# A change to a kernel

A Trainium2 kernel in raw Bass. Each change is traced through the code before it is run; then its result is given, and at the end why.

## The inputs

From the reference program:

~~~python
D_MODEL = 1024
BATCH = 1
SEQ = 512
DEPTH = 2
DEC_BATCH = 8
DEC_SEQ = 16
PAST_LEN = 1024
CHUNK = 64
N_HEADS = 16
HEAD_DIM = D_MODEL // N_HEADS
SB_BLOCK = 128
POOL_WINDOWS = (2, 4, 8, 16)
N_POOL_GROUPS = len(POOL_WINDOWS)
POOL_GROUP = D_MODEL // N_POOL_GROUPS
POOL_MAX = max(POOL_WINDOWS)
D_FF = ((8 * D_MODEL // 3 + 255) // 256) * 256
PLE_DIM = 256
N_POOL = (DEPTH + 1) // 2
N_SB = DEPTH // 2
ALPHA = (2.0 * DEPTH) ** 0.25
BETA = (8.0 * DEPTH) ** -0.25
LN_EPS = 1e-5
SB_SCALE = 1.0 / math.sqrt(HEAD_DIM)
kernel_name = "streaming_pool_stickbreak_hybrid"
_drawn_inputs = setup_inputs
def setup_inputs(seed: int = 0) -> dict:
    key = jax.random.key(seed)
    ks = jax.random.split(key, 20)
    nrm = jax.random.normal
    f32 = jnp.float32
    return {
        "x_prompt": nrm(ks[0], (BATCH, SEQ, D_MODEL), f32),
        "x_sample": nrm(ks[1], (DEC_BATCH, DEC_SEQ, D_MODEL), f32),
        "cache_k": nrm(ks[2], (N_SB, DEC_BATCH, PAST_LEN, N_HEADS, HEAD_DIM), f32),
        "cache_v": nrm(ks[3], (N_SB, DEC_BATCH, PAST_LEN, N_HEADS, HEAD_DIM), f32),
        "state_pool": nrm(ks[4], (N_POOL, DEC_BATCH, POOL_MAX - 1, D_MODEL), f32),
        "p_prompt": nrm(ks[5], (DEPTH, BATCH, SEQ, PLE_DIM), f32),
        "p_sample": nrm(ks[6], (DEPTH, DEC_BATCH, DEC_SEQ, PLE_DIM), f32),
        "ln_g": 1.0 + 0.02 * nrm(ks[7], (DEPTH, 4, D_MODEL), f32),
        "ln_b": 0.02 * nrm(ks[8], (DEPTH, 4, D_MODEL), f32),
        "ffn_w1": nrm(ks[9], (DEPTH, 2, D_MODEL, D_FF), f32) * D_MODEL ** -0.5,
        "ffn_w3": nrm(ks[10], (DEPTH, 2, D_MODEL, D_FF), f32) * D_MODEL ** -0.5,
        "ffn_w2": nrm(ks[11], (DEPTH, 2, D_FF, D_MODEL), f32) * (D_FF ** -0.5 * BETA),
        "pool_w": nrm(ks[12], (N_POOL, N_POOL_GROUPS, POOL_GROUP, POOL_GROUP), f32) * (POOL_GROUP ** -0.5 * BETA),
        "pool_scale": 1.0 + 0.02 * nrm(ks[13], (N_POOL, D_MODEL), f32),
        "sb_w_in": nrm(ks[14], (N_SB, D_MODEL, 3 * D_MODEL), f32) * D_MODEL ** -0.5,
        "sb_w_out": nrm(ks[15], (N_SB, D_MODEL, D_MODEL), f32) * (D_MODEL ** -0.5 * BETA),
        "ple_w_gate": nrm(ks[16], (DEPTH, D_MODEL, D_MODEL), f32) * D_MODEL ** -0.5,
        "ple_b_gate": 0.02 * nrm(ks[17], (DEPTH, D_MODEL), f32),
        "ple_w_proj": nrm(ks[18], (DEPTH, PLE_DIM, D_MODEL), f32) * (PLE_DIM ** -0.5 * BETA),
    }
def setup_inputs(seed=0):
    import zlib
    import numpy as np
    out = dict(_drawn_inputs(seed))
    spreads = {}
    factors = {'pool_scale': 23.673, 'ple_b_gate': 27.28}
    for name, (base, spread) in spreads.items():
        noise = np.random.default_rng([zlib.crc32(name.encode()), seed]).standard_normal(out[name].shape)
        drawn = base * np.exp(spread * noise) if base else spread * noise
        out[name] = __import__('jax').numpy.asarray(drawn.astype(out[name].dtype))
    for name, factor in factors.items():
        out[name] = (out[name] * factor).astype(out[name].dtype)
    return out
~~~

## The kernel

This version passes the check below. Parts that the changes do not touch are left out, as marked.

~~~python
from contextlib import ExitStack
import concourse.bass as bass
from concourse import mybir
P = 128
D_MODEL = 1024
SEQ = 512
DEPTH = 2
DEC_BATCH = 8
DEC_SEQ = 16
PAST = 1024
HEADS = 16
# ... lines 12 to 18 stand in the diff
EPS = 1e-5
SCALE = HEAD_DIM ** -0.5
MASKED = -(2.0 ** 99)
TOKENS = SEQ + DEC_BATCH * DEC_SEQ
TILES = TOKENS // P
PROMPT_TILES = SEQ // P
HALF = TOKENS // 2
DC = D_MODEL // P
FC = D_FF // P
FH = FC // 2
PAIRS = HEADS // 2
# ... lines 30 to 37 left out
UNITS = [("p", 0, 0), ("p", 1, 0), ("p", 0, 1), ("s", 0), ("p", 1, 1), ("s", 1), ("p", 0, 2), ("s", 2), ("p", 1, 2),
# ... lines 39 to 49 left out
class Stage:
    def __init__(self, kind, chunks=(0, 0), what="", layer=0, n=0, half=0, pairs=0, then=""):
        self.kind, self.chunks, self.what, self.layer = kind, chunks, what, layer
        self.n, self.half, self.pairs, self.then = n, half, pairs, then
        self.base = {}
        self.landed = 0
        self.after = None
def plan_stages():
    stages = []
    def add(kind, chunks=(0, 0), **more):
# ... lines 60 to 68 stand in the diff
        pool = layer % 2 == 0
        last = layer == DEPTH - 1
        ffn(layer, 0)
        add("norm", what="norm", layer=layer, n=0, then="window" if pool else "split")
        if pool:
            add("tile", (2, 2), what="pool", layer=layer, half=0)
        else:
            add("attention", (SLOT, SLOT), layer=layer)
            add("tile", (DC, DC), what="out", layer=layer, half=0)
# ... lines 78 to 84 stand in the diff
        st.base = {k: value.get(k, 0) for k in NAMES}
        for k, v in increments(st).items():
            value[k] = value.get(k, 0) + v
    for st, nxt in zip(stages, stages[1:] + [None]):
        after = [s for s in stages[stages.index(st) + 1:] if s.chunks[0]]
        st.after = after[0].chunks if after else None
    return stages
def after(engine, semaphore, value):
    if value:
        engine.wait_ge(semaphore, value)
def adds_late(st):
    return st.what == "norm" and st.n == 1
NAMES = ["w", "gate_full", "up_full", "act_done", "prod_done", "h_hi", "h_lo", "acc_full", "evac_act", "evac_dve",
# ... lines 98 to 110 stand in the diff
            n["res_step"] = 2 * DC
        return n
# ... lines 113 to 119 stand in the diff
            n.update(xt_full=TILES, x_hi=TILES, x_lo=TILES)
        return n
    if st.kind == "ple":
        return {"pt_full": 2, "pt_hi": 2, "pt_lo": 2}
    if st.kind == "attention":
        return {"w": 2 * PAIRS, "x_hi": DC, "x_lo": DC}
    raise ValueError(st.kind)
def streaming_trunk(nc, x_prompt, x_sample, cache_k, cache_v, state_pool, p_prompt, p_sample, ln_g, ln_b, ffn_w1,
# ... lines 128 to 130 left out
    stages = plan_stages()
    attention = next(s for s in stages if s.kind == "attention")
    norms = [s for s in stages if s.kind == "norm" and s.what == "norm"]
    with ExitStack() as ctx:
        def sb(name, shape, dt=F32):
            return ctx.enter_context(nc.sbuf_tensor(name, shape, dt))
        def sem(name):
            return ctx.enter_context(nc.semaphore(name))
        x = sb("x", [P, TILES, D_MODEL])
        y_t = sb("y_t", [P, DC, TOKENS])
# ... lines 141 to 154 left out
        std = sb("std", [P, TILES])
        rstd = sb("rstd", [P, TILES])
        shift = sb("shift", [P, TILES])
        gate_b = sb("gate_b", [P, DEPTH, DC])
        scale_p = sb("scale_p", [P, DC])
        at_xt = ctx.enter_context(nc.sbuf_tensor("region_xt", [P, 2 * DC * TOKENS], F32))
        at_gb = ctx.enter_context(nc.sbuf_tensor("region_gb", [P, 2 * D_MODEL], F32))
        arena_bytes = 76320
        at_arena = ctx.enter_context(nc.sbuf_tensor("region_arena", [P, arena_bytes // 4], F32))
        sizes = {at_xt.name: 8 * DC * TOKENS, at_gb.name: 8 * D_MODEL, at_arena.name: arena_bytes}
        used = {}
        def place(where, name, shape, dt=F32, at=None):
# ... lines 167 to 172 left out
            base = nc.lookup_mls(where.name).memorylocations[0].addr
            return nc.alloc_sbuf_tensor_at(name, shape, dt, offset=base + start)
        xt_hi = place(at_xt, "xt_hi", [P, DC, TOKENS], F32R)
        xt_lo = place(at_xt, "xt_lo", [P, DC, TOKENS], F32R)
# ... lines 177 to 185 left out
        h_hi = place(at_arena, "h_hi", [P, FH, TOKENS], F32R)
        h_lo = place(at_arena, "h_lo", [P, FH, TOKENS], F32R)
        p_tok = place(at_arena, "p_tok", [P, TILES, PLE])
        p_hi = place(at_arena, "p_hi", [P, PLE // P, TOKENS], F32R)
        p_lo = place(at_arena, "p_lo", [P, PLE // P, TOKENS], F32R)
# ... lines 191 to 204 left out
        o_t = y_t
        ps = ctx.enter_context(nc.psum_tensor("ps", [P, 8, 512], F32))
# ... lines 207 to 209 left out
        small_loaded = sem("small_loaded")
        w_loaded = [sem("w_loaded0"), sem("w_loaded1")]
        w_hi_done = sem("w_hi_done")
        w_split = sem("w_split")
        gate_full = sem("gate_full")
        up_full = sem("up_full")
        act_done = sem("act_done")
        prod_done = sem("prod_done")
        h_hi_done = sem("h_hi_done")
        h_lo_done = sem("h_lo_done")
        acc_full = sem("acc_full")
        evac_act = sem("evac_act")
        evac_dve = sem("evac_dve")
        yt_full = sem("yt_full")
# ... lines 224 to 228 left out
        scaled = sem("scaled")
        x_norm = sem("x_norm")
        res_step = sem("res_step")
        xt_full = sem("xt_full")
        x_hi_done = sem("x_hi_done")
        x_lo_done = sem("x_lo_done")
        gb_loaded = sem("gb_loaded")
# ... lines 236 to 241 left out
        pt_lo_done = sem("pt_lo_done")
# ... lines 243 to 262 left out
        ot_dve = sem("ot_dve")
        kv_stored = sem("kv_stored")
        pool_stored = sem("pool_stored")
        y_stored = sem("y_stored")
# ... lines 267 to 278 stand in the diff
            if st.kind == "tile" and st.what == "out":
                w = sb_w_out[0].rearrange("(c p) f -> p c f", p=P)
                return [(0, DC, w[:, :, bass.ds(i * 2 * P + s * P, P)])]
# ... lines 282 to 284 left out
            w = sb_w_in[0].rearrange("(c p) (m f) -> p c m f", p=P, m=3)
            col = bass.ds(i * P, P)
            if s == 0:
# ... lines 288 to 294 stand in the diff
        for st in stages:
            if st.chunks[0]:
                st.landed = landed
# ... lines 298 to 303 left out
        def attend_pool(pool, st):
# ... lines 305 to 310 left out
            with pool.Fori(0, PAIRS) as i:
                col = bass.ds(i * P, P)
                pool.wait_ge(aux_free[0], AUX[0] * i + 5)
                pool.wait_ge(aux_free[1], AUX[1] * i + 5)
                pool.dma_start(k_out[:, :, col], k_tok[:, 0:PROMPT_TILES, :]).then_inc(kv_stored, 16)
                pool.dma_start(ks_out[:, col], k_tok[:, PROMPT_TILES, :]).then_inc(kv_stored, 16)
                pool.dma_start(v_out[:, :, col], v_tok[:, 0:PROMPT_TILES, :]).then_inc(kv_stored, 16)
                pool.dma_start(vs_out[:, col], v_tok[:, PROMPT_TILES, :]).then_inc(kv_stored, 16)
        def cols_of(u):
            return PART_COLS[UNITS[u][2]] if UNITS[u][0] == "p" else 512
        def attend(pe, st, products, moving):
# ... lines 322 to 329 left out
            def project(i, parts):
                aux_wait(i, 0)
                aux_wait(i, 1)
                for n, (s, chunks) in enumerate(parts):
                    for half in range(2):
                        ins = products(s, chunks, moving(xt_hi), moving(xt_lo), (6, 7), first=(n == 0),
                                       last=(n == len(parts) - 1), only=(half,))
# ... lines 337 to 362 left out
            def pair_of_heads(i, begun, last):
                def cached_keys(su):
                    slot = su % 2
# ... lines 366 to 380 left out
                def scores(u):
# ... lines 382 to 384 left out
                    if UNITS[u][0] == "p":
# ... lines 386 to 388 left out
                        first = True
                        for kb, at, mask in blocks:
# ... lines 391 to 394 left out
                            first = False
# ... lines 396 to 424 left out
                def values(u):
# ... lines 426 to 444 left out
                    else:
                        su = UNITS[u][1]
                        slot = su % 2
# ... lines 448 to 488 left out
        def _(sp):
# ... lines 490 to 500 left out
            def load_keys(i, su):
                slot = su % 2
# ... lines 503 to 509 left out
            def load_values(i, su):
                slot = su % 2
# ... lines 512 to 544 left out
        def _(pool):
# ... lines 546 to 563 left out
            def build_bands():
                nw = len(WINDOWS)
                steps = [0]
# ... lines 567 to 612 left out
            own = mask_f[:, 1, :].rearrange("p (b s) -> p b s", s=DEC_SEQ)
            link(pool.affine_select(out=own, in_=own, compare_op=ALU.is_ge, fill=MASKED, base=0,
                                    pattern=[[-DEC_SEQ, DEC_BATCH], [0, DEC_SEQ]], channel_multiplier=1))
            norm_index = 0
            for st in stages:
                b = st.base
# ... lines 619 to 625 stand in the diff
                    if norm_index < len(norms) and norms[norm_index].base["w"] <= attention.base["w"]:
                        load_gb(norms[norm_index])
                    elif norm_index < len(norms) and st.base["w"] > attention.base["w"]:
                        load_gb(norms[norm_index])
# ... lines 630 to 644 left out
                if st.kind == "attention":
                    attend_pool(pool, st)
                    pool.wait_ge(kv_stored, 64 * PAIRS)
                    pool.wait_ge(ot_dve, PAIRS)
# ... lines 649 to 651 left out
            pool.wait_ge(kv_stored, 64 * PAIRS)
            pool.wait_ge(y_stored, 32)
        @block.scalar
        def _(se):
            def cvt(st, n, s, landed_at):
                k = st.chunks[s]
                se.wait_ge(w_loaded[s], landed_at)
                se.activation(w_hi[:, s, 0:k, :], w_raw[:, s, 0:k, :], ACT.Copy).then_inc(w_hi_done, 1)
            def cvt_of(st, i, s):
                cvt(st, None, s, st.landed + block_loads(st) * (i + 1))
            def next_cvt(st, i, s, last):
                if not last:
                    cvt_of(st, i + 1, s)
                elif after_stage(st) is not None:
                    cvt_of(after_stage(st), 0, s)
            first = next(s for s in stages if s.chunks[0])
            for st in stages:
                b = st.base
                if st.kind == "norm":
                    for t in range(TILES + 3):
                        if t >= 3 and st.then != "none":
                            n = t - 3
                            bank = 4 + 2 * (n % 2)
# ... lines 675 to 677 left out
                            se.activation(hi, tile.rearrange("p (c t) -> p c t", t=P), ACT.Copy).then_inc(x_hi_done, 1)
                        if t < TILES and st.what == "norm":
                            se.wait_ge(stat_done, b["stat"] + t + 1)
                            se.activation(std[:, t:t + 1], mv[:, t, 1:2], ACT.Sqrt, bias=eps[:, 0:1]).then_inc(std_done, 1)
                            bank = 2 * (t % 2)
                            u = x[:, t, :] if adds_late(st) else ps[:, bank:bank + 2, :].rearrange("p b n -> p (b n)")
                            se.wait_ge(shift_done, b["x_hat"] + t + 1)
# ... lines 685 to 689 left out
                elif st.kind == "ple":
                    for c in range(PLE // P):
                        se.wait_ge(pt_full, b["pt_full"] + c + 1)
                        se.activation(p_hi[:, c, :], ps[:, 4 + 2 * c:6 + 2 * c, :].rearrange("p b n -> p (b n)")[:, 0:TOKENS],
                                      ACT.Copy).then_inc(pt_hi_done, 1)
# ... lines 695 to 733 stand in the diff
                            se.wait_ge(acc_full, b["acc_full"] + 2 * i + s + 1)
                            if st.half == 0:
                                src = ps[:, 4 + 2 * s:6 + 2 * s, 0:HALF]
                                dst = y_t[:, bass.ds(2 * i + s, 1), :].rearrange("p a (t n) -> p (a t) n", t=2)
                                if st.what == "pool":
                                    se.activation(dst, src, ACT.Copy, scale=scale_p[:, bass.ds(2 * i + s, 1)]).then_inc(evac_act, 1)
                                else:
                                    se.activation(dst, src, ACT.Copy, scale=0.5 if st.what == "down" else 1.0).then_inc(evac_act, 1)
                            next_cvt(st, i, s, last)
                    if st.what == "pool":
                        se.wait_ge(small_loaded, 32)
# ... lines 745 to 747 left out
                elif st.kind == "attention":
                    def aux(i, m, dst, scale=1.0, cols=512, tiled=False):
# ... lines 750 to 753 left out
                        se.activation(dst, src, ACT.Copy, scale=scale).then_inc(aux_free[0], 1)
                    def weights(i, u):
                        se.wait_ge(s_full, NU * i + u + 1)
                        if u >= 3:
                            se.wait_ge(pv_done, NU * i + u - 2)
# ... lines 759 to 764 stand in the diff
                                n = cols_of(u)
                                e = e_buf[:, u % 2, 0:n]
                                se.wait_ge(na_done, NU * i + u + 1)
                                se.activation(e, e, ACT.Exp).then_inc(el_done, 1)
                                se.wait_ge(el_done, 2 * (NU * i + u) + 1)
                                se.activation(e, e, ACT.Ln, bias=1.0).then_inc(el_done, 1)
# ... lines 771 to 788 left out
                            if u in CONVERT_AT and not last:
                                next_cvt(st, i, CONVERT_AT.index(u), last)
                            if u == NU - 1 and not last:
# ... lines 792 to 797 stand in the diff
                        se.activation(o_past[:, :, :], ps[:, 5, P:3 * P].rearrange("p (g n) -> p g n", g=2),
                                      ACT.Copy).then_inc(past_saved, 1)
                    se.preload_act_table_set("natural_log_exp_and_others")
                    aux(0, 0, q_t[:, 0:HALF], SCALE, HALF)
                    aux(0, 1, k_t[:, 0:HALF], 1.0, HALF)
                    pair_of_heads(0, False, False)
# ... lines 804 to 812 stand in the diff
        def _(ve):
            step = [0]
            def link(ins):
# ... lines 816 to 818 left out
            def cvt(n, s, k):
                ve.wait_ge(w_hi_done, n + 1)
                ve.tensor_tensor(w_lo[:, s, 0:k, :], w_raw[:, s, 0:k, :], w_hi[:, s, 0:k, :].bitcast(F32),
                                 ALU.subtract).then_inc(w_split, 1)
            def next_cvt(st, i, s, last):
                if not last:
                    cvt(st.base["w"] + 2 * i + s + 2, s, st.chunks[s])
                elif st.after is not None:
                    cvt(st.base["w"] + 2 * i + s + 2, s, st.after[s])
            def add_residual(done, c):
                y = y_t[:, bass.ds(c, 1), :]
                for n, part in enumerate((xt_hi, xt_lo)):
                    ve.scalar_tensor_tensor(y, part[:, bass.ds(c, 1), :].bitcast(F32), ALPHA, y,
                                            ALU.mult, ALU.add).then_inc(res_step, 1)
                    if n == 0:
                        ve.wait_ge(res_step, done + 1)
            first = next(s for s in stages if s.chunks[0])
# ... lines 836 to 838 left out
            for st in stages:
                b = st.base
                if st.kind == "norm":
                    def residual(t):
                        bank = 2 * (t % 2)
                        u = ps[:, bank:bank + 2, :].rearrange("p b n -> p (b n)")
                        ve.wait_ge(yt_full, b["yt_full"] + t + 1)
                        if adds_late(st):
                            ve.scalar_tensor_tensor(x[:, t, :], x[:, t, :], ALPHA, u, ALU.mult, ALU.add).then_inc(res_done, 1)
# ... lines 848 to 852 left out
                    def shift_of(t):
                        ve.wait_ge(std_done, b["std"] + t + 1)
                        link(ve.reciprocal(rstd[:, t:t + 1], std[:, t:t + 1]))
# ... lines 856 to 868 stand in the diff
                        ve.wait_ge(x_hi_done, b["x_hi"] + t + 1)
                        cols = slice(t * P, (t + 1) * P)
                        hi, lo = (xt_hi, xt_lo) if st.then == "split" else (h_hi, h_lo)
                        ve.tensor_tensor(lo[:, 0:DC, cols],
                                         ps[:, bank:bank + 2, :].rearrange("p b (c t) -> p (b c) t", t=P),
                                         hi[:, 0:DC, cols].bitcast(F32), ALU.subtract).then_inc(x_lo_done, 1)
                    if st.what == "norm" and stages[stages.index(st) - 1].kind == "tile" and st.n == 1 and st.layer == 0:
# ... lines 876 to 888 left out
                elif st.kind == "ple":
                    for c in range(PLE // P):
                        ve.wait_ge(pt_hi_done, b["pt_hi"] + c + 1)
                        ve.tensor_tensor(p_lo[:, c, :], ps[:, 4 + 2 * c:6 + 2 * c, :].rearrange("p b n -> p (b n)")[:, 0:TOKENS],
                                         p_hi[:, c, :].bitcast(F32), ALU.subtract).then_inc(pt_lo_done, 1)
                elif st.kind == "pair":
                    def pair(i, last):
                        next_cvt(st, i, 0, last)
                        ve.wait_ge(act_done, b["act_done"] + i + 1)
# ... lines 898 to 920 stand in the diff
                            if st.half == 1:
                                ve.wait_ge(acc_full, b["acc_full"] + 2 * i + s + 1)
                                dst = y_t[:, bass.ds(2 * i + s, 1), :].rearrange("p a (t n) -> p (a t) n", t=2)
                                ve.scalar_tensor_tensor(dst, ps[:, 4 + 2 * s:6 + 2 * s, 0:HALF], 0.5, dst,
                                                        ALU.mult, ALU.add).then_inc(evac_dve, 1)
                            next_cvt(st, i, s, last)
                            if st.half == 0 and st.what == "down":
                                ve.wait_ge(evac_act, b["evac_act"] + 2 * i + s + 1)
# ... lines 929 to 935 left out
                elif st.kind == "attention":
                    def aux(i, m, dst, scale=None, cols=512, tiled=False):
# ... lines 938 to 941 left out
                        if scale:
                            ve.tensor_scalar(dst, src, scale, None, ALU.mult).then_inc(aux_free[1], 1)
                        else:
                            ve.tensor_copy(dst, src).then_inc(aux_free[1], 1)
# ... lines 946 to 952 left out
                    def finish(i):
                        ve.wait_ge(ot_act, i + 1)
                        ve.wait_ge(past_full, i + 1)
                        for h in range(2):
                            rows = slice(HEAD_DIM * h, HEAD_DIM * (h + 1))
                            dst = o_t[rows, bass.ds(i, 1), SEQ:].rearrange("p a (b s) -> p (a b) s", s=DEC_SEQ)
                            past = ps[rows, 5, P:P + 2 * P].rearrange("p (b h s) -> p b h s", h=2, s=DEC_SEQ)[:, :, h, :]
                            ins = ve.tensor_tensor(dst, dst, past, ALU.add)
                        ins.then_inc(ot_dve, 1)
                    def pair_of_heads(i, begun, last):
# ... lines 963 to 975 left out
                        def softplus(u):
# ... lines 977 to 979 left out
                            dst = sp_p[:, UNITS[u][1], at:at + n]
# ... lines 981 to 988 left out
                        def suffix(u):
                            su = UNITS[u][1]
                            slot = su % 2
# ... lines 992 to 998 left out
                            ve.tensor_tensor_scan(s_sum[:, slot, ::-1], e_buf[:, u % 2, ::-1], relu_s[:, slot, ::-1], start,
                                                  ALU.add, ALU.add).then_inc(sp_done, 1)
                            ve.wait_ge(sp_done, NU * i + u + 1)
                            ve.tensor_tensor(relu_s[:, slot, :], ps[:, u % 4, :], s_sum[:, slot, :],
                                             ALU.subtract).then_inc(arg_done, 1)
# ... lines 1004 to 1031 left out
                    ve.wait_ge(q_blk_zero, 1)
                    evac_q(0)
                    aux(0, 1, k_t[:, HALF:], None, HALF)
                    pair_of_heads(0, False, False)
# ... lines 1036 to 1043 stand in the diff
                    for s in range(2):
                        next_cvt(st, PAIRS - 1, s, True)
        @block.tensor
        def _(pe):
            def products(s, chunks, x_hi, x_lo, bank, first=True, last=True, only=(0, 1)):
                n = len(chunks)
                for j, (cw, cx) in enumerate(chunks):
                    for w, xx in ((w_hi, x_hi), (w_hi, x_lo), (w_lo, x_hi)):
                        for half in only:
                            ins = pe.matmul(ps[:, bank[half], 0:HALF], w[:, s, cw, :],
                                            xx(cx, half), start=(first and j == 0 and w is w_hi and xx is x_hi),
                                            stop=(last and j == n - 1 and w is w_lo), skip_group_check=True)
                return ins
            def moving(t):
# ... lines 1058 to 1077 stand in the diff
                    for t in range(TILES + 2):
                        if t < TILES and st.what == "norm":
                            if t >= 2:
# ... lines 1081 to 1086 stand in the diff
                        if t >= 2 and st.then != "none":
                            n = t - 2
                            if early and n == TILES - 1:
# ... lines 1090 to 1096 stand in the diff
                                pe.wait_ge(x_loaded, 16 * TILES)
                            if n >= 2:
                                pe.wait_ge(x_lo_done, b["x_lo"] + n - 1)
# ... lines 1100 to 1102 left out
                            bank = 4 + 2 * (n % 2)
                            for c in range(DC):
# ... lines 1105 to 1114 left out
                                    ins = pe.matmul(out, state_t[:, chunk], band_state[0:DEC_BATCH * PREV, window, :],
                                                    start=False, stop=True, skip_group_check=True)
                                elif n:
                                    ins = pe.matmul(out[:, 0:PREV], x[96:P, n - 1, chunk], band_prev[96:P, window, 0:PREV],
# ... lines 1119 to 1126 stand in the diff
                    after(pe, evac_dve, b["evac_dve"])
                    after(pe, x_lo_done, b["x_lo"])
                    for c in range(PLE // P):
                        for t in range(TILES):
                            ins = pe.transpose(ps[:, 4 + 2 * c + t // 4, (t % 4) * P:(t % 4 + 1) * P],
                                               p_tok[:, t, c * P:(c + 1) * P], ident[:])
# ... lines 1133 to 1140 stand in the diff
                        pe.wait_ge(w_split, b["w"] + 2 * i + 1)
                        if begun:
                            pe.wait_ge(act_done, b["act_done"] + i)
                        gate_or_up(st, 0, only).then_inc(gate_full, 1)
                        pe.wait_ge(w_split, b["w"] + 2 * i + 2)
                        if begun:
                            pe.wait_ge(prod_done, b["prod_done"] + i)
                        gate_or_up(st, 1, only).then_inc(up_full, 1)
# ... lines 1149 to 1156 stand in the diff
                    free = evac_dve if st.half else evac_act
                    base = b["evac_dve"] if st.half else b["evac_act"]
                    after(pe, pt_lo_done, b["pt_lo"])
                    def tiles(i, begun):
                        for s in range(2):
                            if begun:
                                pe.wait_ge(free, base + 2 * i + s - 1)
                            pe.wait_ge(w_split, b["w"] + 2 * i + s + 1)
                            bank = (4 + 2 * s, 5 + 2 * s)
                            if st.what == "down" and not begun and s == 0:
                                pe.wait_ge(h_lo_done, b["h_lo"] - 1)
# ... lines 1168 to 1173 stand in the diff
                                ins = products(s, same(DC), moving(xt_hi), moving(xt_lo), bank)
                            else:
                                def of(t):
                                    return lambda c, half: t[:, bass.ds(2 * i + c, 1), half * HALF:(half + 1) * HALF]
# ... lines 1178 to 1207 left out
~~~

## The check

Each version is built for the chip and then run in the instruction-level simulator with its race detector on. The run must end, and the outputs must be finite and agree with the reference within bounds. A version can fail by a data race, a semaphore race, a deadlock, NaN or inf, wrong values, a read of memory that it has not written, or a refusal by the build. The simulator fills memory that was never written with NaN and refuses most reads of bytes that still belong to an earlier tile. The race detector takes semaphore waits and drains, with what follows from them, as order. Queue order serves between TensorE's matmuls and transposes, except in the row-tile case below; on another engine it does not order a compute instruction's write after an earlier compute instruction's read, whatever the distance. It also counts as data races, when nothing orders them, two engines on one PSUM bank and 32-partition quadrant, reads included; two matmuls from different row tiles of one tiling mode into one bank and quadrant; and two Pool instructions in which different Q7 cores both read or both write the same 16 partitions, the cores being counted from each operand's start partition. A wait on an engine's compute instruction covers its earlier compute instructions. Most reads of SBUF or PSUM bytes last written under another tensor's name are refused, padding included.

## Change 1, to the kernel above

~~~diff
--- before.py
+++ after.py
@@ -12,7 +12,7 @@
 HEAD_DIM = D_MODEL // HEADS
 WINDOWS = (2, 4, 8, 16)
 PREV = max(WINDOWS) - 1
-SCALED_BY_POOL = 4
+POOL_SCALES = (2, 3)
 D_FF = 2816
 PLE = 256
 ALPHA = (2.0 * DEPTH) ** 0.25
@@ -60,9 +60,9 @@
         stages.append(Stage(kind, chunks, **more))
     def ffn(layer, n):
         for half in range(2):
-            add("pair", (DC, DC), pairs=FH, what="ffn", layer=layer, n=n, half=half)
             if n == 1 and half == 1:
                 add("ple", layer=layer)
+            add("pair", (DC, DC), pairs=FH, what="ffn", layer=layer, n=n, half=half)
             add("tile", (FH, FH), what="down", layer=layer, n=n, half=half)
     add("norm", what="load", then="split", layer=0, n=0)
     for layer in range(DEPTH):
@@ -78,7 +78,7 @@
         add("norm", what="norm", layer=layer, n=1, then="split")
         ffn(layer, 1)
         add("norm", what="norm", layer=layer, n=2, then="split")
-        add("pair", (DC, PLE // P), pairs=DC, what="ple", layer=layer)
+        add("embed", (DC + PLE // P, DC + PLE // P), pairs=DC, layer=layer)
         add("norm", what="norm", layer=layer, n=3, then="none" if last else "split")
     value = {}
     for st in stages:
@@ -98,13 +98,11 @@
          "yt_full", "res_done", "stat", "std", "x_norm", "xt_full", "x_hi", "x_lo", "gb", "x_hat", "scaled", "res_step", "pt_full",
          "pt_hi", "pt_lo"]
 def increments(st):
-    if st.kind == "pair":
+    if st.kind in ("pair", "embed"):
         n = dict.fromkeys(["gate_full", "up_full", "act_done", "prod_done"], st.pairs)
-        if st.what == "ffn":
-            n.update(h_hi=st.pairs, h_lo=st.pairs)
-        else:
-            n.update(res_step=2 * DC)
-        return n | {"w": 2 * st.pairs}
+        if st.kind == "pair":
+            return n | {"w": 2 * st.pairs, "h_hi": st.pairs, "h_lo": st.pairs}
+        return n | {"w": DC, "res_step": 2 * DC}
     if st.kind == "tile":
         n = {"w": DC, "acc_full": DC, ("evac_dve" if st.half else "evac_act"): DC}
         if st.what == "down" and st.half == 0:
@@ -113,7 +111,7 @@
     if st.kind == "norm":
         n = {}
         if st.what == "norm":
-            n = dict.fromkeys(["yt_full", "stat", "std", "x_hat", "x_norm"], TILES) | {"gb": 32, "scaled": SCALED_BY_POOL}
+            n = dict.fromkeys(["yt_full", "stat", "std", "x_hat", "x_norm"], TILES) | {"gb": 32, "scaled": len(POOL_SCALES)}
             if adds_late(st):
                 n["res_done"] = TILES
         if st.then != "none":
@@ -267,12 +265,13 @@
         xp = x_prompt[0].rearrange("(t p) d -> p t d", p=P)
         xs = x_sample.rearrange("b s d -> (b s) d")
         def block_source(st, s, i):
-            if st.kind == "pair" and st.what == "ffn":
+            if st.kind == "pair":
                 w = (ffn_w1, ffn_w3)[s][st.layer, st.n].rearrange("(c p) f -> p c f", p=P)
                 return [(0, DC, w[:, :, bass.ds(i * P + st.half * FH * P, P)])]
-            if st.kind == "pair":
-                w = (ple_w_gate, ple_w_proj)[s][st.layer].rearrange("(c p) f -> p c f", p=P)
-                return [(0, st.chunks[s], w[:, :, bass.ds(i * P, P)])]
+            if st.kind == "embed":
+                gate, proj = (w[st.layer].rearrange("(c p) f -> p c f", p=P) for w in (ple_w_gate, ple_w_proj))
+                col = bass.ds(i * 2 * P + s * P, P)
+                return [(0, DC, gate[:, :, col]), (DC, PLE // P, proj[:, :, col])]
             if st.kind == "tile" and st.what == "down":
                 w = ffn_w2[st.layer, st.n].rearrange("(c p) f -> p c f", p=P)
                 return [(0, FH, w[:, st.half * FH:(st.half + 1) * FH, bass.ds(i * 2 * P + s * P, P)])]
@@ -288,7 +287,7 @@
                 return [(0, DC, w[:, :, 0, col]), (DC, 4, w[:, 0:4, 2, col])]
             return [(0, 4, w[:, 4:8, 2, col]), (4, DC, w[:, :, 1, col])]
         def block_loads(st):
-            return 32 if st.kind == "attention" else 16
+            return 32 if st.kind in ("attention", "embed") else 16
         def iterations(st):
             return st.pairs if st.kind == "pair" else PAIRS if st.kind == "attention" else DC // 2
         landed = 0
@@ -619,7 +618,7 @@
                 if st.kind == "norm" and st.what == "norm":
                     norm_index += 1
                     pool.wait_ge(gb_loaded, b["gb"] + 32)
-                    for t in range(SCALED_BY_POOL):
+                    for t in POOL_SCALES:
                         pool.wait_ge(x_hat_done, b["x_hat"] + t + 1)
                         pool.tensor_tensor(x[:, t, :], x[:, t, :], g_b[:, :], ALU.mult).then_inc(scaled, 1)
                     pool.wait_ge(x_norm, b["x_norm"] + TILES)
@@ -695,39 +694,40 @@
                 elif st.kind == "pair":
                     def pair(i, last):
                         se.wait_ge(gate_full, b["gate_full"] + i + 1)
-                        if st.what == "ple":
-                            se.wait_ge(prod_done, b["prod_done"] + i)
-                        elif not isinstance(i, int) or b["h_lo"] + i:
+                        if not isinstance(i, int) or b["h_lo"] + i:
                             se.wait_ge(h_lo_done, b["h_lo"] + i)
                         gate = ps[:, 0:2, 0:HALF]
                         dst = act[:, :].rearrange("p (t n) -> p t n", t=2)
-                        if st.what == "ffn":
-                            se.activation(dst, gate, ACT.Silu).then_inc(act_done, 1)
-                            next_cvt(st, i, 0, last)
-                        else:
-                            next_cvt(st, i, 0, last)
-                            se.activation(dst, gate, ACT.Sigmoid,
-                                          bias=gate_b[:, st.layer, bass.ds(i, 1)]).then_inc(act_done, 1)
-                        if st.what == "ffn":
-                            se.wait_ge(prod_done, b["prod_done"] + i + 1)
-                            se.activation(h_hi[:, bass.ds(i, 1), :], act[:, :].rearrange("p (a n) -> p a n", a=1),
-                                          ACT.Copy).then_inc(h_hi_done, 1)
+                        se.activation(dst, gate, ACT.Silu).then_inc(act_done, 1)
+                        next_cvt(st, i, 0, last)
+                        se.wait_ge(prod_done, b["prod_done"] + i + 1)
+                        se.activation(h_hi[:, bass.ds(i, 1), :], act[:, :].rearrange("p (a n) -> p a n", a=1),
+                                      ACT.Copy).then_inc(h_hi_done, 1)
                         se.wait_ge(up_full, b["up_full"] + i + 1)
                         next_cvt(st, i, 1, last)
-                    if st.what == "ffn" and b["prod_done"]:
-                        after(se, prod_done, b["prod_done"])
-                    if st.what == "ple":
-                        after(se, h_lo_done, b["h_lo"])
-                        se.wait_ge(small_loaded, 32)
-                    if st.what == "ffn":
-                        se.preload_act_table(ACT.Silu)
-                    else:
-                        se.preload_act_table(ACT.Sigmoid)
+                    after(se, prod_done, b["prod_done"])
+                    se.preload_act_table(ACT.Silu)
                     if not b["h_lo"]:
                         pair(0, False)
                     with se.Fori(0 if b["h_lo"] else 1, st.pairs - 1) as i:
                         pair(i, False)
                     pair(st.pairs - 1, True)
+                elif st.kind == "embed":
+                    def embed(i, last):
+                        for f in range(2):
+                            n = 2 * i + f
+                            se.wait_ge(gate_full, b["gate_full"] + n + 1)
+                            se.wait_ge(prod_done, b["prod_done"] + n)
+                            se.activation(act[:, :].rearrange("p (t n) -> p t n", t=2), ps[:, 0:2, 0:HALF], ACT.Sigmoid,
+                                          bias=gate_b[:, st.layer, bass.ds(n, 1)]).then_inc(act_done, 1)
+                            se.wait_ge(up_full, b["up_full"] + n + 1)
+                            next_cvt(st, i, f, last)
+                    after(se, h_lo_done, b["h_lo"])
+                    se.wait_ge(small_loaded, 32)
+                    se.preload_act_table(ACT.Sigmoid)
+                    with se.Fori(0, DC // 2 - 1) as i:
+                        embed(i, False)
+                    embed(DC // 2 - 1, True)
                 elif st.kind == "tile":
                     def tiles(i, last):
                         for s in range(2):
@@ -759,6 +759,10 @@
                         n = cols_of(u)
                         func = ACT.Exp if UNITS[u][0] == "p" else ACT.Copy
                         se.activation(wt[:, u % 3, 0:n], ps[:, u % 4, 0:n], func).then_inc(wt_done, 1)
+                    def split_o(chunks):
+                        for c in chunks:
+                            se.wait_ge(ot_dve, c + 1)
+                            se.activation(xt_hi[:, c, :], o_t[:, c, :], ACT.Copy).then_inc(x_hi_done, 1)
                     def pair_of_heads(i, begun, last):
                         for u in range(NU + 2):
                             if u < NU:
@@ -792,6 +796,8 @@
                                 aux(i + 1, 0, q_t[:, 0:HALF], SCALE, HALF)
                         if not last:
                             aux(i + 1, 1, k_t[:, 0:HALF], 1.0, HALF)
+                        if last:
+                            split_o(range(DC - 1))
                         se.wait_ge(pv_done, NU * i + NU)
                         se.activation(o_t[:, bass.ds(i, 1), 0:SEQ], ps[:, 4:5, :], ACT.Copy)
                         se.activation(o_t[:, bass.ds(i, 1), SEQ:], ps[:, 5:6, 0:P], ACT.Copy).then_inc(ot_act, 1)
@@ -804,9 +810,7 @@
                     with se.Fori(1, PAIRS - 1) as i:
                         pair_of_heads(i, True, False)
                     pair_of_heads(PAIRS - 1, True, True)
-                    se.wait_ge(ot_dve, PAIRS)
-                    for c in range(DC):
-                        se.activation(xt_hi[:, c, :], o_t[:, c, :], ACT.Copy).then_inc(x_hi_done, 1)
+                    split_o([DC - 1])
                     for s in range(2):
                         next_cvt(st, PAIRS - 1, s, True)
         @block.vector
@@ -856,13 +860,13 @@
                         ve.scalar_tensor_tensor(shift[:, t:t + 1], mv[:, t, 0:1], -1.0, rstd[:, t:t + 1],
                                                 ALU.mult, ALU.mult).then_inc(shift_done, 1)
                     def normalise(t):
-                        if t < SCALED_BY_POOL:
-                            ve.wait_ge(scaled, b["scaled"] + t + 1)
+                        if t == 0:
+                            ve.wait_ge(gb_loaded, b["gb"] + 32)
+                        if t in POOL_SCALES:
+                            ve.wait_ge(scaled, b["scaled"] + POOL_SCALES.index(t) + 1)
                         else:
                             ve.wait_ge(x_hat_done, b["x_hat"] + t + 1)
                             link(ve.tensor_tensor(x[:, t, :], x[:, t, :], g_b[:, :], ALU.mult))
-                        if t == 0:
-                            ve.wait_ge(gb_loaded, b["gb"] + 32)
                         ve.tensor_tensor(x[:, t, :], x[:, t, :], b_b[:, :], ALU.add).then_inc(x_norm, 1)
                     def low(t):
                         bank = 4 + 2 * (t % 2)
@@ -898,23 +902,33 @@
                         ve.wait_ge(up_full, b["up_full"] + i + 1)
                         gate = act[:, :].rearrange("p (t n) -> p t n", t=2)
                         up = ps[:, 2:4, 0:HALF]
-                        if st.what == "ffn":
-                            ve.tensor_tensor(gate, gate, up, ALU.mult).then_inc(prod_done, 1)
-                            ve.wait_ge(h_hi_done, b["h_hi"] + i + 1)
-                            ve.tensor_tensor(h_lo[:, bass.ds(i, 1), :], act[:, :].rearrange("p (a n) -> p a n", a=1),
-                                             h_hi[:, bass.ds(i, 1), :].bitcast(F32), ALU.subtract).then_inc(h_lo_done, 1)
-                        else:
-                            ve.tensor_tensor(y_t[:, bass.ds(i, 1), :].rearrange("p a (t n) -> p (a t) n", t=2),
-                                             gate, up, ALU.mult).then_inc(prod_done, 1)
+                        ve.tensor_tensor(gate, gate, up, ALU.mult).then_inc(prod_done, 1)
+                        ve.wait_ge(h_hi_done, b["h_hi"] + i + 1)
+                        ve.tensor_tensor(h_lo[:, bass.ds(i, 1), :], act[:, :].rearrange("p (a n) -> p a n", a=1),
+                                         h_hi[:, bass.ds(i, 1), :].bitcast(F32), ALU.subtract).then_inc(h_lo_done, 1)
                         next_cvt(st, i, 1, last)
-                        if st.what == "ple":
-                            ve.wait_ge(prod_done, b["prod_done"] + i + 1)
-                            add_residual(b["res_step"] + 2 * i, i)
-                    if st.what == "ple":
-                        after(ve, x_lo_done, b["x_lo"])
                     with ve.Fori(0, st.pairs - 1) as i:
                         pair(i, False)
                     pair(st.pairs - 1, True)
+                elif st.kind == "embed":
+                    def embed(i, last):
+                        for f in range(2):
+                            n = 2 * i + f
+                            ve.wait_ge(act_done, b["act_done"] + n + 1)
+                            ve.wait_ge(up_full, b["up_full"] + n + 1)
+                            ve.tensor_tensor(y_t[:, bass.ds(n, 1), :].rearrange("p a (t n) -> p (a t) n", t=2),
+                                             act[:, :].rearrange("p (t n) -> p t n", t=2), ps[:, 2:4, 0:HALF],
+                                             ALU.mult).then_inc(prod_done, 1)
+                            if not (last and f == 1):
+                                next_cvt(st, i, f, last)
+                            ve.wait_ge(prod_done, b["prod_done"] + n + 1)
+                            add_residual(b["res_step"] + 2 * n, n)
+                            if last and f == 1:
+                                next_cvt(st, i, f, last)
+                    after(ve, x_lo_done, b["x_lo"])
+                    with ve.Fori(0, DC // 2 - 1) as i:
+                        embed(i, False)
+                    embed(DC // 2 - 1, True)
                 elif st.kind == "tile":
                     def tiles(i, last):
                         for s in range(2):
@@ -1036,8 +1050,9 @@
                     with ve.Fori(1, PAIRS - 1) as i:
                         pair_of_heads(i, True, False)
                     pair_of_heads(PAIRS - 1, True, True)
-                    finish(PAIRS - 1)
                     for c in range(DC):
+                        if c == DC - 1:
+                            finish(PAIRS - 1)
                         ve.wait_ge(x_hi_done, b["x_hi"] + c + 1)
                         ve.tensor_tensor(xt_lo[:, c, :], o_t[:, c, :], xt_hi[:, c, :].bitcast(F32),
                                          ALU.subtract).then_inc(x_lo_done, 1)
@@ -1058,20 +1073,26 @@
                 return lambda c, half: t[:, c, half * HALF:(half + 1) * HALF]
             same = lambda n: [(c, c) for c in range(n)]
             def gate_or_up(st, s, only=(0, 1)):
-                own = (p_hi, p_lo) if s and st.what == "ple" else (xt_hi, xt_lo)
-                return products(s, same(st.chunks[s]), moving(own[0]), moving(own[1]), (2 * s, 2 * s + 1), only=only)
+                return products(s, same(DC), moving(xt_hi), moving(xt_lo), (2 * s, 2 * s + 1), only=only)
+            def embed_gate(slot, only=(0, 1)):
+                return products(slot, same(DC), moving(xt_hi), moving(xt_lo), (0, 1), only=only)
+            def embed_proj(slot, only=(0, 1)):
+                return products(slot, [(DC + c, c) for c in range(PLE // P)], moving(p_hi), moving(p_lo), (2, 3), only=only)
             def starts_early(st):
-                return st.kind == "pair" and stages[stages.index(st) - 1].what == "norm"
+                return st.kind in ("pair", "embed") and stages[stages.index(st) - 1].what == "norm"
             pe.wait_ge(const_step, 5)
             pe.wait_ge(const_r, 1)
             for st in stages:
                 b = st.base
                 if st.kind == "norm":
                     if st.what == "norm":
-                        after(pe, evac_act, b["evac_act"])
-                        after(pe, evac_dve, b["evac_dve"])
-                        after(pe, prod_done, b["prod_done"])
-                        after(pe, res_step, b["res_step"])
+                        last_stage = increments(stages[stages.index(st) - 1])
+                        def wait_y(missing):
+                            for semaphore, key, steps in ((evac_act, "evac_act", 1), (evac_dve, "evac_dve", 1),
+                                                          (prod_done, "prod_done", 1), (res_step, "res_step", 2)):
+                                after(pe, semaphore, b[key] - (missing * steps if key in last_stage else 0))
+                        after(pe, act_done, b["act_done"])
+                        wait_y(1)
                     nxt = (stages + [None])[stages.index(st) + 1]
                     early = nxt is not None and starts_early(nxt)
                     banks_read, read = (res_done, "res_done") if adds_late(st) else (x_hat_done, "x_hat")
@@ -1081,6 +1102,8 @@
                                 pe.wait_ge(banks_read, b[read] + t - 1)
                             bank = 2 * (t % 2)
                             for c in range(DC):
+                                if t == 0 and c == DC - 1:
+                                    wait_y(0)
                                 ins = pe.transpose(ps[:, bank + c // 4, (c % 4) * P:(c % 4 + 1) * P],
                                                    y_t[:, c, t * P:(t + 1) * P], ident[:])
                             ins.then_inc(yt_full, 1)
@@ -1090,7 +1113,10 @@
                                 pe.wait_ge(x_lo_done, b["x_lo"] + 3)
                                 after(pe, banks_read, b[read] + (TILES if st.what == "norm" else 0))
                                 pe.wait_ge(w_split, nxt.base["w"] + 1)
-                                gate_or_up(nxt, 0, only=(0,))
+                                if nxt.kind == "pair":
+                                    gate_or_up(nxt, 0, only=(0,))
+                                else:
+                                    embed_gate(0, only=(0,))
                             if st.what == "norm":
                                 pe.wait_ge(x_norm, b["x_norm"] + n + 1)
                             elif n == 0:
@@ -1119,8 +1145,12 @@
                                                     start=False, stop=True, skip_group_check=True)
                             ins.then_inc(xt_full, 1)
                             if early and n == TILES - 1:
-                                pe.wait_ge(w_split, nxt.base["w"] + 2)
-                                gate_or_up(nxt, 1, only=(0,))
+                                if nxt.kind == "pair":
+                                    pe.wait_ge(w_split, nxt.base["w"] + 2)
+                                    gate_or_up(nxt, 1, only=(0,))
+                                else:
+                                    pe.wait_ge(pt_lo_done, nxt.base["pt_lo"])
+                                    embed_proj(0, only=(0,))
                 elif st.kind == "ple":
                     pe.wait_ge(p_loaded, 32 * (st.layer + 1))
                     after(pe, evac_act, b["evac_act"])
@@ -1133,8 +1163,6 @@
                         ins.then_inc(pt_full, 1)
                 elif st.kind == "pair":
                     after(pe, x_lo_done, b["x_lo"])
-                    if st.what == "ple":
-                        after(pe, pt_lo_done, b["pt_lo"])
                     early = starts_early(st)
                     def pair(i, begun):
                         only = (1,) if early and isinstance(i, int) else (0, 1)
@@ -1149,8 +1177,23 @@
                     pair(0, b["act_done"] > 0)
                     with pe.Fori(1, st.pairs) as i:
                         pair(i, True)
+                elif st.kind == "embed":
+                    after(pe, x_lo_done, b["x_lo"])
+                    after(pe, pt_lo_done, b["pt_lo"])
+                    def embed(i):
+                        for f in range(2):
+                            n = 2 * i + f
+                            only = (1,) if isinstance(i, int) and n == 0 else (0, 1)
+                            pe.wait_ge(w_split, b["w"] + n + 1)
+                            pe.wait_ge(act_done, b["act_done"] + n)
+                            embed_gate(f, only).then_inc(gate_full, 1)
+                            pe.wait_ge(prod_done, b["prod_done"] + n)
+                            embed_proj(f, only).then_inc(up_full, 1)
+                    embed(0)
+                    with pe.Fori(1, DC // 2) as i:
+                        embed(i)
                 elif st.kind == "tile":
-                    if st.what != "down":
+                    if st.what == "pool":
                         after(pe, x_lo_done, b["x_lo"])
                     after(pe, evac_act, b["evac_act"])
                     after(pe, evac_dve, b["evac_dve"])
@@ -1168,6 +1211,11 @@
                                 products(s, same(FH - 1), moving(h_hi), moving(h_lo), bank, last=False)
                                 pe.wait_ge(h_lo_done, b["h_lo"])
                                 ins = products(s, [(FH - 1, FH - 1)], moving(h_hi), moving(h_lo), bank, first=False)
+                            elif st.what == "out" and not begun and s == 0:
+                                for c in range(DC):
+                                    pe.wait_ge(x_lo_done, b["x_lo"] - DC + c + 1)
+                                    ins = products(s, [(c, c)], moving(xt_hi), moving(xt_lo), bank, first=(c == 0),
+                                                   last=(c == DC - 1))
                             elif st.what == "down":
                                 ins = products(s, same(FH), moving(h_hi), moving(h_lo), bank)
                             elif st.what == "out":
~~~

### Trace

**1. Inventory, in diff order.**
- `POOL_SCALES = (2, 3)`: Pool scales x tiles 2 and 3 only. `scaled` rises by 2 per norm.
- `ple` moves before the second half's `pair`: banks 4-7, p_hi, p_lo.
- `embed` replaces the ple pair: chunks (10, 10), 8 products, w 8, res_step 16.
- `block_source`/`block_loads`: two loads per slot, 32 counts.
- ACT `pair` loses its ple branches; ACT `embed` is new.
- ACT attention: `split_o` writes xt_hi chunks 0-6 before the last o_t evacuation.
- DVE `normalise`, DVE `pair`/`embed`, and `finish(7)` placed inside the xt_lo loop.
- PE: `embed_gate`/`embed_proj`, `wait_y`, early start, the embed stage, and the "out" tile waiting chunk by chunk.

**2. Scaling.** Does DVE read g_b before it is loaded? At t=0 `ve.wait_ge(gb_loaded, b["gb"] + 32)` now stands before the multiply. Tiles 0, 1, 4 wait `x_hat` + 1, 2, 5, then multiply through `link`, then add b_b. Tiles 2 and 3 wait `scaled` + 1 and + 2. Pool produces these after `x_hat` + 3 and + 4, and `.index(t) + 1` gives the same numbers. The next norm's base is 2 higher, matching `len(POOL_SCALES)`. Pool's later wait for `x_norm` + 5 covers every DVE read of g_b and b_b, since the adds follow the multiplies. The engines never touch the same x tile unordered.

**3. The moved `ple`.** The order is now tile half 0, ple, pair half 1, tile half 1. Tile half 0 accumulates in banks 4-7, which ACT evacuates. PE's `after(pe, evac_act, b["evac_act"])` in ple now has a base including those eight evacuations, so the transposes into 4-7 start on free banks. Per c, ACT reads and then DVE reads after `pt_hi`; PE meanwhile writes only the other pair. Pair half 1 uses banks 0-3. Tile half 1 waits `after(pe, pt_lo_done, b["pt_lo"])`, whose base includes this ple.

Can h_hi/h_lo writes in pair half 1 damage p_hi? In the old order p_hi was written before tile half 1 read h_hi/h_lo, so those ranges had to be disjoint. By sizes, 28160 + 28160 + 3 × 5120 = 71680 bytes fit in 76320. The layer 1 rewrite of p_hi is behind `pt_full`, after PE's layer 0 reads. The p_tok load lines are left out; the printed wait is still `32 * (st.layer + 1)`.

**4. Embed loads and conversions.** `iterations` falls to DC // 2 = 4. Each slot gets `(0, DC, gate)` and `(DC, 2, proj)`, 10 chunks, inside the 12 that attention's two loads fill. ACT waits `st.landed + 32 * (i + 1)`. Four iterations of two slots make 8 conversions, equal to `"w": DC`. At i=3 DVE waits `w_hi_done` for index base+8 and base+9, the next stage's first two. The columns `i*2P + s*P` give output chunk 2i+s, and gate_b and y_t use n = 2i+f. The sync loop issuing them is left out.

**5. Embed across engines.**
- n=0: PE waits `w_split` + 1 and `act_done` + 0, fills bank 1 (bank 0 was started early), and increments `gate_full`. It then waits `prod_done` + 0 and fills bank 3.
- n=1: slot 1, `w_split` + 2, `act_done` + 1 before banks 0-1, `prod_done` + 1 before banks 2-3.
- n=4: slot 0 of block 2, converted after `up_full` + 3, by which time PE has finished slot 0 of block 1.
- n=7: the last product, the residual, then DVE's final conversion.

Is `act` overwritten under DVE? ACT waits `prod_done` + n before sigmoid n, and initially `h_lo_done`. Is slot f converted while PE reads its proj part? `next_cvt` follows `up_full` + n + 1, the last matmul using that slot. For y_t, the product is waited on through `prod_done` before `add_residual`, and the second add waits `done + 1`. No cycle appears: DVE's conversion waits on ACT, which waits on `up_full`, already produced.

**6. Early start.** In the n=2 norm PE waits `x_lo` + 3 (tokens 0-383 cover half 0's 320), `x_hat` + 5 and `w_split` + 1, then writes bank 0. After the last transpose it waits `pt_lo_done` and writes bank 2 from slot 0, chunks 8 and 9. Both parts lie in slot 0, so no second `w_split` is needed. `only = (1,)` at n=0 completes banks 1 and 3; n=1 uses both halves.

**7. `wait_y`.** Is anything read or overwritten too soon when one chunk is missing?
- After tile half 1: `evac_dve` - 1 leaves chunk 7, whose accumulation sits in banks 6-7. Transposes at t=0 write banks 0-1 and read y_t chunks 0-6.
- After embed: `prod_done` - 1 and `res_step` - 2 leave chunk 7 alone. The last product may still read banks 2-3. The last sigmoid read banks 0-1, hence `after(pe, act_done, b["act_done"])`. PE touches banks 2-3 only at t=1, after `wait_y(0)` at c=7.
- After "pool" or "out": `evac_act` - 1, and chunk 6's evacuation lies behind all earlier ACT reads.

Each producer handles chunk 7 last, so the reduced count names the right chunks.

**8. Attention tail, ACT and DVE.** ACT reads o_t chunk c after `ot_dve` c + 1. `finish(c)` itself waited `ot_act`, so both engines' parts are complete. Can writing xt_hi overtake PE's projection reads? By then ACT has waited `s_full` for every unit of pair 7, and no pair 8 needs projecting. The interleaving of `project` is left out, so that rests on pair 7's projections preceding its last scores. The `ot_dve` 7 wait needs `finish(6)`. DVE's pair body is partly left out, but only `finish(PAIRS - 1)` remains outside it, so `finish(6)` belongs inside.

DVE takes chunks 0-6 after `x_hi` 1-7, then `finish(7)` waits `ot_act` 8, which ACT reaches after `split_o(range(7))` without needing `xt_lo`. ACT's `split_o([7])` waits `ot_dve` 8, then DVE waits `x_hi` 8. This is a chain, not a cycle.

**9. The "out" tile.** This looks most dangerous: x_lo for chunk 0 may finish while ACT still evacuates bank 4 and DVE's `finish(7)` reads bank 5, and s=0 writes banks 4 and 5. PE first meets `pe.wait_ge(w_split, b["w"] + 2 * i + s + 1)`. That conversion is issued by DVE after its whole chunk loop, including `finish(7)`, and by ACT after `split_o([7])`. The bank reads are therefore complete. The per-chunk waits run from base-7 to base, covering the eight chunks. `first=(c == 0)` clears once and `last` closes at c=7. ACT's later y_t writes wait `acc_full`, behind DVE's and ACT's o_t reads.

**10. Operands.** GpSimd touches only SBUF. `embed` keeps the old product's operands: one PSUM input, f32 act, f32r weights. Sigmoid takes a [P,1] bias, and `small_loaded` is waited on first.

**11. Weighing.** No printed line yields a fault. The riskiest new access is the early `out` product into banks 4-5, closed by the `w_split` wait. Next is the t=0 transpose after embed, closed by the `act_done` wait and bank choice. The remaining doubt lies in the left-out sync loads and attention interleaving. The forecast is a pass.

Verdict before the run: it passes the check (chance of passing: 86 in 100).

### Result

The version passed the check.

## Why change 1 passed

A near version failed with a data race:

~~~text
PsumBankConflict: PSUM bank conflict (core 0): Activation READ(ps) and the earlier PE WRITE(ps) both use PSUM bank 0, partitions 0-31, and nothing orders them: the earlier instruction is PE instruction #7238 and engine Activation is only synchronized with PE instructions through #7222.
Prior Instruction I-7625 :  PE Matmult out=[dt.float32@ps_set+384:[[4096, 128], [1, 128]]] in=[dt.float32@ident_set:[[128, 128], [1, 128]], dt.float32@y_t_set+1920:[[5120, 128], [1, 128]]] start_tensor_calc=True stop_tensor_calc=True is_transpose=True tile_size=(128, 128) tile_position=(0, 0) 
[cut]
~~~

From that version to this one:

~~~diff
--- before.py
+++ after.py
@@ -1092,4 +1092,5 @@
                                                           (prod_done, "prod_done", 1), (res_step, "res_step", 2)):
                                 after(pe, semaphore, b[key] - (missing * steps if key in last_stage else 0))
+                        after(pe, act_done, b["act_done"])
                         wait_y(1)
                     nxt = (stages + [None])[stages.index(st) + 1]
~~~

The place most likely to break is the norm after `embed`. `wait_y(1)` lets PE begin with one y_t chunk unfinished: `prod_done` at its base minus 1 and `res_step` at its base minus 2 prove only product and residual 6. The last sigmoid, n=7, still reads `ps[:, 0:2, 0:HALF]`, banks 0-1, which the t=0 transposes overwrite.

`after(pe, act_done, b["act_done"])` closes this, because that base includes all eight sigmoids. Banks 2-3, read by the last product, are first written at t=1, behind `wait_y(0)` at c=7.

The near version differs only by lacking that line. Its message names an Activation read and a PE transpose write in PSUM bank 0, partitions 0-31. The PE operands, `ps_set+384` and `y_t_set+1920` with rows of 640 tokens, are c=3 of tile t=0, a transpose issued before `wait_y(0)`. The Activation instruction is cut from the message, but the added line waits on `act_done` alone, and PE's earlier `act_done` wait in `embed` already covers sigmoids 0-6, so the other party is the n=7 sigmoid.

The deciding rule is that two engines on one bank and quadrant need an order between them. The check and the message state it, and the Trainium skill's PSUM page says such a pair raises a hardware error. The pass itself shows nothing about a chip.

The trace in hindsight. The forecast was right. Step 7 decided it: it names the last sigmoid on banks 0-1 and the `act_done` wait, the very line whose absence fails in the near version. Recounted: 71680 bytes in step 3, 8 conversions in step 4, and the waits from base-7 to base in step 9 all hold. Step 4 left the sync loads open, and step 8 leaned on the left-out interleaving of `project` and on an inferred place for `finish(6)`; the pass settles these for the simulator. The final weighing ranked the early `out` product as riskier than the transpose after `embed`, though the near version shows the latter was where a missing line fails.

To carry over. When a wait is relaxed so that PE starts before the previous stage's last step is finished, list every engine still reading the PSUM banks PE writes first, and check that a remaining wait covers each one's last read.
